# A change to a kernel

A Trainium2 kernel in Tile. Each change is traced through the code before it is run; then its result is given, and at the end why.

## The inputs

From the reference program:

~~~python
D_MODEL = 2048
BATCH = 1
SEQ = 256
DEPTH = 2
HEAD_DIM = 128
N_GROUPS = 4
HEADS_PER_GROUP = D_MODEL // (N_GROUPS * HEAD_DIM)
GROUP_WIDTH = HEADS_PER_GROUP * HEAD_DIM
DIFF_QK_DIM = HEAD_DIM // 2
Q_BLOCK = 128
MOBA_BLOCK = 256
MOBA_TOPK = 3
MOBA_Q_CHUNK = 32
ROPE_THETA = 10000.0
NORM_EPS = 1e-6
DIFF_SUBLN_EPS = 1e-5
FFN_HIDDEN = -(-8 * D_MODEL // (3 * 256)) * 256
SPLIT_SIZES = (GROUP_WIDTH, GROUP_WIDTH, GROUP_WIDTH, HEADS_PER_GROUP,
               GROUP_WIDTH, GROUP_WIDTH, GROUP_WIDTH,
               GROUP_WIDTH, GROUP_WIDTH, GROUP_WIDTH,
               GROUP_WIDTH, GROUP_WIDTH, GROUP_WIDTH)
IN_COLS = sum(SPLIT_SIZES)
kernel_name = 'hybrid_parallel_heads_fox_moba_diff_stickbreak'
_drawn_inputs = setup_inputs
def setup_inputs(seed: int = 0) -> dict:
    key = jax.random.key(seed)
    ks = jax.random.split(key, 16)
    f32 = jnp.float32
    def nrm(k, shape, scale):
        return jax.random.normal(k, shape, f32) * scale
    return {
        'x': nrm(ks[0], (BATCH, SEQ, D_MODEL), 1.0),
        'w_in': nrm(ks[1], (DEPTH, D_MODEL, IN_COLS), D_MODEL ** -0.5),
        'b_fgate': nrm(ks[2], (DEPTH, HEADS_PER_GROUP), 0.1),
        'w_out': nrm(ks[3], (DEPTH, D_MODEL, D_MODEL), D_MODEL ** -0.5),
        'diff_lq1': nrm(ks[4], (DEPTH, DIFF_QK_DIM), 0.1),
        'diff_lk1': nrm(ks[5], (DEPTH, DIFF_QK_DIM), 0.1),
        'diff_lq2': nrm(ks[6], (DEPTH, DIFF_QK_DIM), 0.1),
        'diff_lk2': nrm(ks[7], (DEPTH, DIFF_QK_DIM), 0.1),
        'diff_subln': 1.0 + nrm(ks[8], (DEPTH, HEAD_DIM), 0.02),
        'attn_norm': 1.0 + nrm(ks[9], (DEPTH, D_MODEL), 0.02),
        'w_gate': nrm(ks[10], (DEPTH, D_MODEL, FFN_HIDDEN), D_MODEL ** -0.5),
        'w_up': nrm(ks[11], (DEPTH, D_MODEL, FFN_HIDDEN), D_MODEL ** -0.5),
        'w_down': nrm(ks[12], (DEPTH, FFN_HIDDEN, D_MODEL), FFN_HIDDEN ** -0.5),
        'ffn_norm': 1.0 + nrm(ks[13], (DEPTH, D_MODEL), 0.02),
        'final_norm': 1.0 + nrm(ks[14], (D_MODEL,), 0.02),
    }
def setup_inputs(seed=0):
    import zlib
    import numpy as np
    out = dict(_drawn_inputs(seed))
    spreads = {}
    factors = {'b_fgate': 4.133, 'diff_subln': 5.739, 'ffn_norm': 3.142, 'final_norm': 2.795}
    for name, (base, spread) in spreads.items():
        noise = np.random.default_rng([zlib.crc32(name.encode()), seed]).standard_normal(out[name].shape)
        drawn = base * np.exp(spread * noise) if base else spread * noise
        out[name] = jnp.asarray(drawn.astype(out[name].dtype))
    for name, factor in factors.items():
        out[name] = (out[name] * factor).astype(out[name].dtype)
    return out
~~~

## The kernel

This version passes the check below.

~~~python
import math
from collections import deque
from contextlib import ExitStack
import numpy as np
import concourse.bass as bass
import concourse.tile as tile
from concourse import mybir
from concourse._compat import with_exitstack
F32 = mybir.dt.float32
F32R = mybir.dt.float32r
BF16 = mybir.dt.bfloat16
AF = mybir.ActivationFunctionType
ALU = mybir.AluOpType
AX = mybir.AxisListType.X
PSUM = bass.MemoryType.PSUM
P = 128
D = 2048
S = 256
DEPTH = 2
WARM = 9
NH = 4
HD = 128
GW = NH * HD
NJ = D // P
FFN = 5632
NF = FFN // P
NFP = NF // 2
EPS = 1e-6
SUB_EPS = 1e-5
NEG = -3.0e38
ORDER = ("diff", "moba", "fox", "sb")
COL0 = {"fox": 0, "moba": 3 * GW + NH, "diff": 6 * GW + NH, "sb": 9 * GW + NH}
FG0 = 3 * GW
HEAD0 = {"fox": 0, "moba": 4, "diff": 8, "sb": 12}
def pair_columns(name, which, hp):
    c0 = COL0[name] + (0 if which == "q" else GW) + hp * 2 * HD
    base = c0 + np.arange(2 * HD).reshape(2, HD)
    if name == "moba":
        h = base.reshape(2, 2, 64)
        return h.transpose(1, 0, 2).reshape(-1)
    if name == "diff":
        h = base.reshape(2, 2, 2, 32)
        return h.transpose(2, 0, 1, 3).reshape(-1)
    return base.reshape(-1)
C_COS = {"moba": 0, "diff": 512}
C_ID = 1024
C_ONE = C_ID + P
C_U = C_ONE + P
C_SL = C_U + P
C_KEEP = C_SL + P
C_TRI = C_KEEP
C_NU = C_TRI + P
C_NONE = C_NU + P
C_MQ = C_NONE + P
C_MK = C_MQ + P
C_ALL = C_MK + P
def constants():
    c = np.zeros((P, C_ALL), np.float32)
    pos = np.arange(S, dtype=np.float32)
    for name, dim in (("moba", HD), ("diff", HD // 2)):
        inv = (1.0 / (np.float32(10000.0) ** (np.arange(0, dim, 2, dtype=np.float32) / np.float32(dim)))).astype(np.float32)
        ang = (pos[:, None] * inv[None, :]).astype(np.float32)
        r = P // (dim // 2)
        c[:, C_COS[name]:C_COS[name] + S] = np.tile(np.cos(ang).T, (r, 1))
        c[:, C_COS[name] + S:C_COS[name] + 2 * S] = np.tile(np.sin(ang).T, (r, 1))
    i = np.arange(P)[:, None]
    j = np.arange(P)[None, :]
    for at, m in ((C_ID, i == j), (C_ONE, i == i + 0 * j), (C_U, i > j), (C_TRI, i <= j), (C_SL, i < j)):
        c[:, at:at + P] = m
    c[:, C_NU:C_NU + P] = -1.0 * (i >= j)
    c[:, C_NONE:C_NONE + P] = -1.0
    c[:, C_MQ:C_MQ + P] = np.where(j > i, NEG, 0.0)
    c[:, C_MK:C_MK + P] = np.where(j <= i, NEG, 0.0)
    return c
V_GA, V_GF, V_WF, V_SUB, V_B, V_LAM = 0, 16, 32, 96, 97, 104
V_LAYER = V_LAM + 4 * 64
V_FIN = DEPTH * V_LAYER
V_ALL = V_FIN + 16
def lay_out(inp):
    x_t = np.ascontiguousarray(inp["x"][0].T.reshape(NJ, P, S).transpose(1, 0, 2))
    vec = np.zeros((P, V_ALL), np.float32)
    blocks = np.empty((sum(n for _, _, n in plan()), P, 1024), np.float32)
    at = 0
    def put(w, rows, cols, wide):
        nonlocal at
        m = w[rows][:, cols] if not isinstance(cols, slice) else w[rows, cols]
        k = 1024 // wide
        nb = m.shape[0] // (k * P)
        blocks[at:at + nb] = m.reshape(nb, k, P, wide).transpose(0, 2, 1, 3).reshape(nb, P, 1024)
        at += nb
    every = slice(None)
    for l in range(DEPTH):
        v = vec[:, l * V_LAYER:(l + 1) * V_LAYER]
        v[:, V_GA:V_GA + 16] = inp["attn_norm"][l].reshape(16, P).T
        v[:, V_GF:V_GF + 16] = inp["ffn_norm"][l].reshape(16, P).T
        v[:, V_WF:V_WF + 64] = inp["w_in"][l][:, FG0:FG0 + NH].reshape(16, P, NH).transpose(1, 0, 2).reshape(P, 64)
        v[:, V_SUB] = inp["diff_subln"][l]
        v[:, V_B:V_B + NH] = inp["b_fgate"][l]
        for n, name in enumerate(("diff_lq1", "diff_lk1", "diff_lq2", "diff_lk2")):
            v[:, V_LAM + 64 * n:V_LAM + 64 * (n + 1)] = inp[name][l]
        for kind, what, nb in plan():
            if what[0] != l:
                continue
            if kind == "pair":
                put(inp["w_in"][l], every, pair_columns(*what[1:]), 256)
            elif kind == "v":
                c0 = COL0[what[1]] + 2 * GW
                put(inp["w_in"][l], every, slice(c0, c0 + GW), 512)
            elif kind == "out":
                order = np.concatenate([HEAD0[g] * P + np.arange(GW) for g in ORDER])
                put(inp["w_out"][l], order, np.arange(what[1] * 256, what[1] * 256 + 256), 256)
            elif kind == "ffn":
                c = slice(what[1] * 256, what[1] * 256 + 256)
                for kb in range(4):
                    rows = slice(kb * 512, kb * 512 + 512)
                    put(inp["w_gate"][l], rows, c, 256)
                    put(inp["w_up"][l], rows, c, 256)
            else:
                put(inp["w_down"][l], every, slice(what[1] * 256, what[1] * 256 + 256), 256)
    vec[:, V_FIN:V_FIN + 16] = inp["final_norm"].reshape(16, P).T
    return {"x_t": x_t, "vec": vec, "w": blocks, "consts": constants()}
def plan():
    out = []
    for l in range(DEPTH):
        for g in ORDER:
            pairs = [("pair", (l, g, which, hp), 4) for which in ("q", "k") for hp in range(2)]
            v = [("v", (l, g), 8)]
            out += v + pairs if g == ORDER[0] else pairs + v
        out += [("out", (l, c), 4) for c in range(8)]
        out += [("ffn", (l, c), 8) for c in range(NFP)]
        out += [("down", (l, c), 11) for c in range(8)]
    return out
@with_exitstack
def trunk(ctx: ExitStack, tc: tile.TileContext, x_t, vec, w, consts, y_t):
    nc = tc.nc
    V, A, G, T = nc.vector, nc.scalar, nc.gpsimd, nc.tensor
    cp = ctx.enter_context(tc.tile_pool(name="cp", bufs=1))
    big = ctx.enter_context(tc.tile_pool(name="big", bufs=1))
    wp = ctx.enter_context(tc.tile_pool(name="wp", bufs=3))
    tp = ctx.enter_context(tc.tile_pool(name="tp", bufs=2))
    ps = ctx.enter_context(tc.tile_pool(name="ps", bufs=4, space=PSUM))
    ctx.enter_context(tc.manual_schedule())
    n_blocks = sum(n for _, _, n in plan())
    raws, halves = {}, {}
    RAW, SPLIT = 4, 3
    def load(b):
        raws[b] = wp.tile([P, 1024], F32, name=f"raw{b}", tag="raw", bufs=RAW)
        nc.sync.dma_start(raws[b], w[b])
    def split_parts(b, parts=1):
        raw = raws.pop(b)
        hi = wp.tile([P, 1024], F32R, name=f"hi{b}", tag="hi", bufs=SPLIT)
        lo = wp.tile([P, 1024], F32R, name=f"lo{b}", tag="lo", bufs=SPLIT)
        n = 1024 // parts
        for i in range(parts):
            c = slice(i * n, i * n + n)
            A.activation(hi[:, c], raw[:, c], AF.Copy)
            V.tensor_tensor(lo[:, c], raw[:, c], hi[:, c].bitcast(F32), op=ALU.subtract)
            yield
        halves[b] = (hi, lo)
    def split(b):
        for _ in split_parts(b):
            pass
    vecs = cp.tile([P, V_ALL], F32, name="vecs")
    x_all = big.tile([P, NJ, S], F32, name="x_all")
    xs = [x_all[:, j] for j in range(NJ)]
    con = cp.tile([P, C_KEEP], F32, name="con")
    con_in = big.tile([P, C_ALL - C_KEEP], F32, name="con_in", tag="t13")
    nc.scalar.dma_start(vecs[:, :V_GF], vec[:, :V_GF])
    beside = {b: [(x_all[:, 2 * b:2 * b + 2], x_t[:, 2 * b:2 * b + 2])] for b in range(1, NJ // 2)}
    for b, (to, of, c0, c1) in enumerate([(con, consts, C_ID, C_KEEP), (con, consts, 512, C_ID), (con, consts, 0, 512),
                                          (vecs, vec, V_GF, V_ALL)]):
        beside[NJ // 2 + b] = [(to[:, c0:c1], of[:, c0:c1])]
    beside[NJ // 2 + 4] = [(con_in, consts[:, C_KEEP:])]
    raws[0] = wp.tile([P, 1024], F32, name="raw0", tag="raw", bufs=RAW)
    for j in range(2):
        nc.sync.dma_start(xs[j], x_t[:, j])
        nc.sync.dma_start(raws[0][:, j * 512:j * 512 + 512], w[0][:, j * 512:j * 512 + 512])
    loaded, done_split = 1, 0
    def run_ahead(b):
        nonlocal loaded, done_split
        while done_split < min(b + SPLIT, n_blocks):
            while loaded < min(done_split + RAW, n_blocks):
                for to, of in beside.get(loaded, ()):
                    nc.sync.dma_start(to, of)
                load(loaded)
                loaded += 1
            if done_split < NJ // 2:
                parts = split_parts(done_split, 1 if done_split else 2)
                for j in range(2 * done_split, 2 * done_split + 2):
                    halves_of_x(j, vcol(0, V_GA + j))
                    next(parts, None)
                for _ in parts:
                    pass
            else:
                split(done_split)
            done_split += 1
    def cst(at, n=P):
        return con[:, at:at + n]
    ident = cst(C_ID)
    id_bf = cp.tile([P, P], BF16, name="id_bf")
    mq_bf = cp.tile([P, P], BF16, name="mq_bf")
    mk_bf = cp.tile([P, P], BF16, name="mk_bf")
    con_r = cp.tile([P, 4, P], F32R, name="con_r")
    tri_r, nu_r, none_r, one_r = (con_r[:, n] for n in range(4))
    def vcol(l, at, n=1):
        return vecs[:, l * V_LAYER + at:l * V_LAYER + at + n]
    evacs, background, spare = deque(), deque(), deque()
    def step(queue):
        if queue:
            try:
                next(queue[0])
            except StopIteration:
                queue.popleft()
                return step(queue)
    def tick():
        step(evacs)
        step(background)
        step(spare)
    def finish(steps):
        while True:
            try:
                next(steps)
            except StopIteration as e:
                return e.value
    def drain(queue):
        while queue:
            step(queue)
    xh = {}
    state = {}
    def new_norm():
        state["acc"] = tp.tile([P, S], F32, name="acc", tag="acc", bufs=1)
    def square_sum(j):
        if j == 0:
            A.activation(state["acc"], xs[0], AF.Square)
        else:
            sq = tp.tile([P, S], F32, name="sq", tag="sq")
            A.activation(sq, xs[j], AF.Square)
            G.tensor_tensor(state["acc"], state["acc"], sq, op=ALU.add)
    def halves_of_x(j, gain, E=V):
        xh[j] = big.tile([P, 2 * S], F32R, name=f"xh{j}", tag=f"xh{j}")
        A.activation(xh[j][:, :S], xs[j], AF.Copy, scale=gain)
        E.scalar_tensor_tensor(xh[j][:, S:], xs[j], gain, xh[j][:, :S].bitcast(F32), op0=ALU.mult, op1=ALU.subtract)
    def inv_sqrt(out, v, n):
        t = tp.tile([P, 2, 8], F32, name="isq", tag="isq")
        A.activation(t[:, 0, :n], v, AF.Ln)
        A.activation(t[:, 0, :n], t[:, 0, :n], AF.Exp, scale=-0.5)
        V.tensor_tensor(t[:, 1, :n], t[:, 0, :n], t[:, 0, :n], op=ALU.mult)
        V.tensor_tensor(t[:, 1, :n], t[:, 1, :n], v, op=ALU.mult)
        V.tensor_scalar(t[:, 1, :n], t[:, 1, :n], -0.5, 1.5, op0=ALU.mult, op1=ALU.add)
        V.tensor_tensor(out, t[:, 0, :n], t[:, 1, :n], op=ALU.mult)
    def diag_product(cols):
        diag = tp.tile([P, 2, P], F32, name="diag", tag="diag", bufs=1)
        for t in range(2):
            V.tensor_scalar(diag[:, t], ident, cols[:, t:t + 1], None, op0=ALU.mult)
        yield
        pbc = ps.tile([P, 512], F32, name="pbc", tag="at")
        for t in range(2):
            T.matmul(pbc[:, t * P:(t + 1) * P], cst(C_ONE), diag[:, t], start=t == 0, stop=t == 1)
        return pbc
    def norm_steps():
        acc = state["acc"]
        yield
        pst = ps.tile([P, 512], F32, name="pss", tag="at")
        for t in range(2):
            T.matmul(pst[:, t:t + 1], acc[:, t * P:(t + 1) * P], cst(C_ONE, 1), start=t == 0, stop=t == 1)
        yield
        v = tp.tile([P, 2], F32, name="v", tag="nv")
        V.tensor_scalar(v, pst[:, :2], 1.0 / D, EPS, op0=ALU.mult, op1=ALU.add)
        rcol = tp.tile([P, 2], F32, name="rcol", tag="rcol")
        inv_sqrt(rcol, v, 2)
        pbc = yield from diag_product(rcol)
        rbc = tp.tile([P, S], F32, name="rbc", tag="rbc", bufs=1)
        A.activation(rbc, pbc[:, :S], AF.Copy)
        state["rcol"], state["rbc"] = rcol, rbc
    def attn_norm_steps(l):
        yield from norm_steps()
        rbc = state["rbc"]
        rope = tp.tile([P, 4, S], F32, name="rope", tag="rope", bufs=1)
        for n in range(4):
            V.tensor_tensor(rope[:, n], con[:, n * S:(n + 1) * S], rbc, op=ALU.mult)
        state["rope"] = {"moba": (rope[:, 0], rope[:, 1]), "diff": (rope[:, 2], rope[:, 3])}
    block = 0
    def pair_product(src):
        nonlocal block
        out = ps.tile([P, 2, S], F32, name="pp", tag="mm")
        for kb in range(4):
            run_ahead(block)
            hi, lo = halves.pop(block)
            for kk in range(4):
                k = kb * 4 + kk
                xk = src[k]
                for c in range(2):
                    at = kk * 256 + c * P
                    T.matmul(out[:, c], hi[:, at:at + P], xk[:, S:], start=k == 0 and c == 0, stop=False)
                    T.matmul(out[:, c], lo[:, at:at + P], xk[:, :S], start=False, stop=False)
                    T.matmul(out[:, c], hi[:, at:at + P], xk[:, :S], start=False, stop=k == NJ - 1 and c == 1)
            block += 1
            tick()
        return out
    def v_product():
        nonlocal block
        outs = [ps.tile([P, GW], F32, name=f"pv{t}", tag="mm") for t in range(2)]
        for kb in range(8):
            run_ahead(block)
            hi, lo = halves.pop(block)
            for kk in range(2):
                k = kb * 2 + kk
                wh, wl = hi[:, kk * GW:(kk + 1) * GW], lo[:, kk * GW:(kk + 1) * GW]
                for t in range(2):
                    xhi, xlo = xh[k][:, t * P:(t + 1) * P], xh[k][:, S + t * P:S + (t + 1) * P]
                    T.matmul(outs[t], xlo, wh, start=k == 0, stop=False)
                    T.matmul(outs[t], xhi, wl, start=False, stop=False)
                    T.matmul(outs[t], xhi, wh, start=False, stop=k == NJ - 1)
            block += 1
            tick()
        return outs
    def product(sources, n_b, tags=("mm",), split_halves=True):
        nonlocal block
        outs = [[ps.tile([P, 2 * S], F32, name=f"po{c}", tag=t) for c in range(2)] for t in tags]
        for kb in range(n_b):
            for n in range(len(tags)):
                run_ahead(block)
                hi, lo = halves.pop(block)
                for kk in range(4):
                    k = kb * 4 + kk
                    xk = sources(k)
                    for c in range(2):
                        at = kk * 256 + c * P
                        end = k == 4 * n_b - 1
                        if split_halves:
                            T.matmul(outs[n][c], hi[:, at:at + P], xk, start=k == 0, stop=False)
                            T.matmul(outs[n][c][:, S:], lo[:, at:at + P], xk[:, :S], start=False, stop=end)
                        else:
                            o = outs[n][c][:, :S]
                            T.matmul(o, hi[:, at:at + P], xk[:, S:], start=k == 0, stop=False)
                            T.matmul(o, lo[:, at:at + P], xk[:, :S], start=False, stop=False)
                            T.matmul(o, hi[:, at:at + P], xk[:, :S], start=False, stop=end)
                block += 1
                tick()
        return outs
    heads = {}
    def tmp(n, shape, name, dtype=F32):
        return big.tile(shape, dtype, name=name, tag=f"t{n}")
    def rope_pair(name, out, hp, pp):
        cos, sin = state["rope"][name]
        mc = tp.tile([P, 2, S], F32, name="mc", tag="mc", bufs=1)
        ms = tp.tile([P, 2, S], F32, name="ms", tag="ms", bufs=1)
        V.tensor_tensor(mc, pp, cos[:, None, :].to_broadcast([P, 2, S]), op=ALU.mult)
        V.tensor_tensor(ms, pp, sin[:, None, :].to_broadcast([P, 2, S]), op=ALU.mult)
        n = 64 if name == "moba" else 32
        yield
        for i in range(P // n):
            if i * n == 64:
                yield
            r = slice(i * n, (i + 1) * n)
            h = 2 * hp + i * n // 64
            to = 0 if name == "moba" else 64 * (i % 2)
            V.tensor_tensor(out[to:to + n, h], mc[r, 0], ms[r, 1], op=ALU.subtract)
            V.tensor_tensor(out[to + n:to + 2 * n, h], mc[r, 1], ms[r, 0], op=ALU.add)
    def plain_pair(out, hp, pp, scale):
        rbc = state["rbc"][:, None, :].to_broadcast([P, 2, S])
        if scale is None:
            V.tensor_tensor(out[:, 2 * hp:2 * hp + 2], pp, rbc, op=ALU.mult)
        else:
            V.scalar_tensor_tensor(out[:, 2 * hp:2 * hp + 2], pp, scale, rbc, op0=ALU.mult, op1=ALU.mult)
        yield
    def softmax_steps(scores, scale, p0, p1, rs, pair_scale=None):
        s0, s1 = scores
        mx = tp.tile([P, 8], F32, name="mx", tag="mx")
        n = 4 // len(s0)
        for i, s in enumerate(s0):
            V.tensor_reduce(mx[:, n * i:n * i + n], s, axis=AX, op=ALU.max, negate=True)
        for i in range(2):
            V.tensor_reduce(mx[:, 4 + 2 * i:6 + 2 * i], s1[i], axis=AX, op=ALU.max, negate=True)
        if scale != 1.0:
            V.tensor_scalar(mx, mx, scale, None, op0=ALU.mult)
        yield
        sums = tp.tile([P, 8], F32, name="sums", tag="sums")
        for u in range(4):
            A.activation(p0[:, u], s0[u // n][:, u % n], AF.Exp, bias=mx[:, u:u + 1], scale=scale, accum_out=sums[:, u:u + 1])
        yield
        for u in range(4):
            A.activation(p1[:, u], s1[u // 2][:, u % 2], AF.Exp, bias=mx[:, 4 + u:5 + u], scale=scale,
                         accum_out=sums[:, 4 + u:5 + u])
        yield
        V.reciprocal(rs, sums)
    def transpose_steps(p0, p1, units, t0, t1):
        a = ps.tile([P, 2, S], F32, name="pta", tag="at")
        b = ps.tile([P, 2, P], F32, name="ptb", tag="at")
        for i, u in enumerate(units):
            T.transpose(a[:, i, :P], p0[:, u], ident)
            T.transpose(a[:, i, P:], p1[:, u, :P], ident)
            T.transpose(b[:, i], p1[:, u, P:], ident)
        yield
        A.activation(t0, a, AF.Copy)
        V.tensor_copy(t1, b)
        yield
    def new_mixed(name, hp):
        i = HEAD0[name] // 2 + hp
        return big.tile([P, 2, 2 * S], F32R, name=f"mix{i}", tag=f"m{i}")
    def mixed_done(name, hp, t):
        for c in range(2):
            heads[HEAD0[name] + 2 * hp + c] = t[:, c]
    def wait_for(ready):
        while "v" not in ready:
            yield
        return ready["v"]
    def pv_steps(name, t0, t1, ready):
        v = yield from wait_for(ready)
        outs = []
        for hp in range(2):
            o = ps.tile([P, 2, S], F32, name="po", tag="at")
            for i in range(2):
                h = 2 * hp + i
                T.matmul(o[:, i], v[:, 0, h * P:(h + 1) * P], t0[:, h], start=i == 0, stop=False)
                T.matmul(o[:, i, P:], v[:, 1, h * P:(h + 1) * P], t1[:, h], start=False, stop=i == 1)
            outs.append(o)
        yield
        for hp, o in enumerate(outs):
            m = new_mixed(name, hp)
            A.activation(m[:, :, :S], o, AF.Copy)
            V.tensor_tensor(m[:, :, S:], o, m[:, :, :S].bitcast(F32), op=ALU.subtract)
            mixed_done(name, hp, m)
        yield
    def gate_steps(l):
        for _ in range(22):
            yield
        acc = big.tile([P, NH, S], F32, name="gacc", tag="m6")
        wf = tp.tile([P, NJ, NH], F32, name="wf", tag="wf", bufs=1)
        V.tensor_tensor(wf, vcol(l, V_WF, 64).rearrange("p (j h) -> p j h", h=NH),
                        vcol(l, V_GA, 16)[:, :, None].to_broadcast([P, NJ, NH]), op=ALU.mult)
        yield
        for j in range(NJ):
            for i in range(2):
                h, g = i, 2 + i
                if j == 0:
                    V.tensor_scalar(acc[:, h], xs[j], wf[:, j, h:h + 1], None, op0=ALU.mult)
                    G.tensor_scalar(acc[:, g], xs[j], wf[:, j, g:g + 1], None, op0=ALU.mult)
                else:
                    V.scalar_tensor_tensor(acc[:, h], xs[j], wf[:, j, h:h + 1], acc[:, h], op0=ALU.mult, op1=ALU.add)
                    t = tp.tile([P, S], F32, name="gt", tag="gt", bufs=1)
                    G.tensor_scalar(t, xs[j], wf[:, j, g:g + 1], None, op0=ALU.mult)
                    G.tensor_tensor(acc[:, g], acc[:, g], t, op=ALU.add)
                yield
        state["gate", l] = acc
    def gate_end_steps(l):
        while ("gate", l) not in state:
            yield
        acc = state["gate", l]
        pf = ps.tile([P, 2, 256], F32, name="pf", tag="at")
        for t in range(2):
            for h in range(NH):
                T.matmul(pf[:, t, h:h + 1], acc[:, h, t * P:(t + 1) * P], cst(C_ONE, 1), start=t == 0 and h == 0,
                         stop=t == 1 and h == NH - 1)
        yield
        f = tp.tile([P, 2, NH], F32, name="f", tag="f", bufs=1)
        e = tp.tile([P, 2, NH], F32, name="e", tag="e", bufs=1)
        for t in range(2):
            V.scalar_tensor_tensor(f[:, t], pf[:, t, :NH], state["rcol"][:, t:t + 1], vcol(l, V_B, NH),
                                   op0=ALU.mult, op1=ALU.add)
        A.activation(e, f, AF.Abs)
        A.activation(e, e, AF.Exp, scale=-1.0)
        A.activation(e, e, AF.Ln, bias=1.0)
        yield
        ls = tp.tile([P, 2, NH], F32, name="ls", tag="ls", bufs=1)
        V.scalar_tensor_tensor(ls, f, 0.0, e, op0=ALU.min, op1=ALU.subtract)
        hi = tp.tile([P, 2, NH], F32R, name="ls_hi", tag="ls_hi", bufs=1)
        V.tensor_copy(hi, ls)
        V.tensor_tensor(ls, ls, hi.bitcast(F32), op=ALU.subtract)
        return hi.bitcast(F32), ls
    def fox_steps(l, q, k, ready):
        ls = yield from gate_end_steps(l)
        p0, p1 = tmp(7, [P, 4, P], "p0"), tmp(6, [P, 4, S], "p1")
        t0, t1 = tmp(10, [P, 4, S], "t0"), tmp(11, [P, 4, P], "t1")
        d0 = tmp(12, [P, 2, NH, P], "d0", F32R)
        d1 = [tmp(t, [P, NH, S], f"d1{t}", F32R) for t in (13, 8)]
        for i in range(2):
            for h in range(NH):
                V.tensor_scalar(d0[:, i, h], cst(C_U), ls[i][:, 0, h:h + 1], None, op0=ALU.mult)
                V.tensor_scalar(d1[i][:, h], cst(C_ONE, S), ls[i][:, 1, h:h + 1], None, op0=ALU.mult)
            yield
        s0 = ps.tile([P, NH, P], F32, name="s0", tag="at")
        for h in range(NH):
            T.matmul(s0[:, h], q[:, h, :P], k[:, h, :P], start=h == 0, stop=False)
        for i in range(2):
            T.matmul(s0, tri_r, d0[:, i], start=False, stop=False)
        for h in range(NH):
            T.matmul(s0[:, h], id_bf, mq_bf, start=False, stop=h == NH - 1)
        yield
        s1 = []
        for n in range(2):
            s = ps.tile([P, 2, S], F32, name=f"s1{n}", tag="at")
            of = slice(2 * n, 2 * n + 2)
            for c in range(2):
                T.matmul(s[:, c], q[:, 2 * n + c, P:], k[:, 2 * n + c], start=c == 0, stop=False)
            for i in range(2):
                T.matmul(s[:, :, :P], one_r, d0[:, i, of], start=False, stop=False)
                T.matmul(s, tri_r, d1[i][:, of], start=False, stop=False)
            for c in range(2):
                T.matmul(s[:, c, P:], id_bf, mq_bf, start=False, stop=c == 1)
            s1.append(s)
            yield
        rs = tp.tile([P, 8], F32, name="rs", tag="rs")
        yield from softmax_steps(([s0], s1), 1.0, p0, p1, rs)
        yield from finish_softmax("fox", p0, p1, rs, t0, t1, ready)
    def finish_softmax(name, p0, p1, rs, t0, t1, ready):
        for u in range(4):
            V.tensor_scalar(p0[:, u], p0[:, u], rs[:, u:u + 1], None, op0=ALU.mult)
            V.tensor_scalar(p1[:, u], p1[:, u], rs[:, 4 + u:5 + u], None, op0=ALU.mult)
        yield
        for hp in range(2):
            yield from transpose_steps(p0, p1, (2 * hp, 2 * hp + 1), t0[:, 2 * hp:2 * hp + 2], t1[:, 2 * hp:2 * hp + 2])
        yield from pv_steps(name, t0, t1, ready)
    def moba_steps(l, q, k, ready):
        p0, p1 = tmp(7, [P, 4, P], "p0"), tmp(6, [P, 4, S], "p1")
        t0, t1 = tmp(10, [P, 4, S], "t0"), tmp(11, [P, 4, P], "t1")
        scores = yield from score_steps([(q[:, h], k[:, h]) for h in range(NH)], 1)
        rs = tp.tile([P, 8], F32, name="rs", tag="rs")
        yield from softmax_steps(scores, HD ** -0.5, p0, p1, rs)
        yield from finish_softmax("moba", p0, p1, rs, t0, t1, ready)
    def score_steps(units, banks):
        n = 4 // banks
        s0, s1 = [], []
        for i in range(banks):
            s = ps.tile([P, n, P], F32, name=f"s0{i}", tag="at")
            for c in range(n):
                qu, ku = units[n * i + c]
                T.matmul(s[:, c], qu[:, :P], ku[:, :P], start=c == 0, stop=False)
            for c in range(n):
                T.matmul(s[:, c], id_bf, mq_bf, start=False, stop=c == n - 1)
            s0.append(s)
        yield
        for i in range(2):
            s = ps.tile([P, 2, S], F32, name=f"s1{i}", tag="at")
            for c in range(2):
                qu, ku = units[2 * i + c]
                T.matmul(s[:, c], qu[:, P:], ku, start=c == 0, stop=False)
            for c in range(2):
                T.matmul(s[:, c, P:], id_bf, mq_bf, start=False, stop=c == 1)
            s1.append(s)
        yield
        return s0, s1
    def diff_steps(l, q, k, ready):
        t0, t1 = tmp(10, [P, 4, S], "t0"), tmp(11, [P, 4, P], "t1")
        nlam = state["nlam", l]
        for hp in range(2):
            p0, p1 = tmp(7 + 2 * hp, [P, 4, P], f"p0{hp}"), tmp(6 + 2 * hp, [P, 4, S], f"p1{hp}")
            units = [(q[s * 64:(s + 1) * 64, h], k[s * 64:(s + 1) * 64, h]) for s in range(2) for h in (2 * hp, 2 * hp + 1)]
            scores = yield from score_steps(units, 2)
            rs = tp.tile([P, 8], F32, name="rs", tag="rs")
            yield from softmax_steps(scores, (HD // 2) ** -0.5, p0, p1, rs)
            second = rs.rearrange("p (t s h) -> p t s h", t=2, s=2)[:, :, 1]
            V.tensor_scalar(second, second, nlam, None, op0=ALU.mult)
            for i in range(2):
                for pt, o in ((p0, 0), (p1, 4)):
                    V.tensor_scalar(pt[:, i], pt[:, i], rs[:, o + i:o + i + 1], None, op0=ALU.mult)
                    V.scalar_tensor_tensor(pt[:, i], pt[:, 2 + i], rs[:, o + 2 + i:o + 3 + i], pt[:, i],
                                           op0=ALU.mult, op1=ALU.add)
            yield
            yield
            yield from transpose_steps(p0, p1, (0, 1), t0[:, 2 * hp:2 * hp + 2], t1[:, 2 * hp:2 * hp + 2])
        v = yield from wait_for(ready)
        os_ = tmp(12, [P, 2, NH, P], "os")
        sq = tmp(13, [P, 2, NH, P], "osq")
        ss = tp.tile([P, 2, NH], F32, name="ss", tag="ss")
        po = []
        for t in range(2):
            o = ps.tile([P, NH, P], F32, name=f"on{t}", tag="at")
            for h in range(NH):
                vh = [v[:, c, h * P:(h + 1) * P] for c in range(2)]
                T.matmul(o[:, h], t0[:, h, t * P:(t + 1) * P], vh[0], start=h == 0, stop=t == 0 and h == NH - 1)
                if t:
                    T.matmul(o[:, h], t1[:, h], vh[1], start=False, stop=h == NH - 1)
            po.append(o)
        yield
        for t in range(2):
            A.activation(sq[:, t], po[t], AF.Square)
            V.tensor_reduce(ss[:, t], sq[:, t], axis=AX, op=ALU.add)
        yield
        V.tensor_scalar(ss, ss, 1.0 / HD, SUB_EPS, op0=ALU.mult, op1=ALU.add)
        ro = tp.tile([P, 2, NH], F32, name="ro", tag="ro")
        inv_sqrt(ro.rearrange("p t h -> p (t h)"), ss.rearrange("p t h -> p (t h)"), 8)
        yield
        for t in range(2):
            V.tensor_tensor(os_[:, t], po[t], ro[:, t, :, None].to_broadcast([P, NH, P]), op=ALU.mult)
        yield
        gs = state["gsub", l]
        for hp in range(2):
            o = ps.tile([P, 2, S], F32, name="ot", tag="at")
            for i in range(2):
                for t in range(2):
                    T.transpose(o[:, i, t * P:(t + 1) * P], os_[:, t, 2 * hp + i], ident)
            m = new_mixed("diff", hp)
            yield
            A.activation(m[:, :, :S], o, AF.Copy, scale=gs)
            V.scalar_tensor_tensor(m[:, :, S:], o, gs, m[:, :, :S].bitcast(F32), op0=ALU.mult, op1=ALU.subtract)
            mixed_done("diff", hp, m)
            yield
    def sb_steps(l, q, k, ready):
        e0, e1 = tmp(6, [P, 4, S], "e0"), tmp(7, [P, 4, P], "e1")
        n0, n1 = tmp(8, [P, 4, S], "n0"), tmp(9, [P, 4, P], "n1")
        t0, t1 = tmp(10, [P, 4, S], "t0"), tmp(11, [P, 4, P], "t1")
        z0 = []
        for i in range(2):
            z = ps.tile([P, 2, S], F32, name=f"z{i}", tag="at")
            for c in range(2):
                h = 2 * i + c
                T.matmul(z[:, c], k[:, h, :P], q[:, h], start=c == 0, stop=c == 1)
            z0.append(z)
        z1 = ps.tile([P, 4, P], F32, name="z1", tag="at")
        for h in range(NH):
            T.matmul(z1[:, h], k[:, h, P:], q[:, h, P:], start=h == 0, stop=h == NH - 1)
        yield
        for i in range(2):
            A.activation(e0[:, 2 * i:2 * i + 2], z0[i], AF.Abs)
        A.activation(e1, z1, AF.Abs)
        yield
        A.activation(e0, e0, AF.Exp, scale=-1.0)
        A.activation(e1, e1, AF.Exp, scale=-1.0)
        A.activation(e0, e0, AF.Ln, bias=1.0)
        A.activation(e1, e1, AF.Ln, bias=1.0)
        yield
        for i in range(2):
            V.scalar_tensor_tensor(n0[:, 2 * i:2 * i + 2], z0[i], 0.0, e0[:, 2 * i:2 * i + 2], op0=ALU.max, op1=ALU.add)
        V.scalar_tensor_tensor(n1, z1, 0.0, e1, op0=ALU.max, op1=ALU.add)
        strict = cst(C_SL)[:, None, :].to_broadcast([P, NH, P])
        V.tensor_tensor(n0[:, :, :P], n0[:, :, :P], strict, op=ALU.mult)
        V.tensor_tensor(n1, n1, strict, op=ALU.mult)
        yield
        h0, h1 = tmp(12, [P, 4, S], "h0", F32R), tmp(13, [P, 4, P], "h1", F32R)
        l0, l1 = tmp(6, [P, 4, S], "l0", F32R), tmp(7, [P, 4, P], "l1", F32R)
        for hi, lo, full in ((h0, l0, n0), (h1, l1, n1)):
            A.activation(hi, full, AF.Copy)
            V.tensor_tensor(lo, full, hi.bitcast(F32), op=ALU.subtract)
        yield
        yield
        for i in range(2):
            of = slice(2 * i, 2 * i + 2)
            for a, b in ((h0, h1), (l0, l1)):
                T.matmul(z0[i], nu_r, a[:, of], start=False, stop=False, skip_group_check=True)
                T.matmul(z0[i][:, :, P:], none_r, b[:, of], start=False, stop=False, skip_group_check=True)
            for c in range(2):
                T.matmul(z0[i][:, c, :P], id_bf, mk_bf, start=False, stop=c == 1, skip_group_check=True)
        for b in (h1, l1):
            T.matmul(z1, nu_r, b, start=False, stop=False, skip_group_check=True)
        for h in range(NH):
            T.matmul(z1[:, h], id_bf, mk_bf, start=False, stop=h == NH - 1, skip_group_check=True)
        yield
        for i in range(2):
            A.activation(t0[:, 2 * i:2 * i + 2], z0[i], AF.Exp)
        A.activation(t1, z1, AF.Exp)
        yield
        yield from pv_steps("sb", t0, t1, ready)
    STEPS = {"fox": fox_steps, "moba": moba_steps, "diff": diff_steps, "sb": sb_steps}
    def setup_steps():
        while loaded < 16:
            yield
        V.tensor_copy(id_bf, ident)
        V.tensor_copy(mq_bf, con_in[:, C_MQ - C_KEEP:C_MQ - C_KEEP + P])
        V.tensor_copy(mk_bf, con_in[:, C_MK - C_KEEP:C_MK - C_KEEP + P])
        A.activation(con_r[:, :3], con_in[:, :3 * P].rearrange("p (n c) -> p n c", n=3), AF.Copy)
        A.activation(one_r, cst(C_ONE), AF.Copy)
        yield
        e = tp.tile([P, DEPTH, 2], F32, name="le", tag="le", bufs=1)
        for l in range(DEPTH):
            lv = vcol(l, V_LAM, 256).rearrange("p (a b d) -> p a b d", a=2, b=2)
            pr = tp.tile([P, 2, 64], F32, name="pr", tag="pr", bufs=1)
            V.tensor_tensor(pr, lv[:, :, 0], lv[:, :, 1], op=ALU.mult)
            V.tensor_reduce(e[:, l], pr, axis=AX, op=ALU.add)
        yield
        A.activation(e, e, AF.Exp)
        yield
        for l in range(DEPTH):
            init = 0.8 - 0.6 * math.exp(-0.3 * l)
            nl = cp.tile([P, 1], F32, name=f"nlam{l}")
            V.tensor_tensor(nl, e[:, l, 1:2], e[:, l, 0:1], op=ALU.subtract)
            V.tensor_scalar(nl, nl, -init, None, op0=ALU.add)
            state["nlam", l] = nl
            gs = cp.tile([P, 1], F32, name=f"gsub{l}")
            V.tensor_scalar(gs, vcol(l, V_SUB), 1.0 - init, None, op0=ALU.mult)
            state["gsub", l] = gs
        yield
    def first_squares():
        for j in range(NJ):
            square_sum(j)
            if j % 2:
                yield
    def attention(l):
        if l == 0:
            evacs.append(first_squares())
        evacs.append(attn_norm_steps(l))
        for n, name in enumerate(ORDER):
            at = 3 * (n % 2)
            qk = {"q": tmp(at, [P, NH, S], "q"), "k": tmp(at + 1, [P, NH, S], "k")}
            vt = tmp(at + 2, [P, 2, GW], "v")
            ready = {}
            def v_part():
                outs = v_product()
                if n:
                    drain(evacs)
                evacs.append(v_steps(vt, outs, ready))
                if n:
                    drain(evacs)
            def pairs():
                for which in ("q", "k"):
                    for hp in range(2):
                        pp = pair_product(xh)
                        if name in ("moba", "diff"):
                            evacs.append(rope_pair(name, qk[which], hp, pp))
                        else:
                            evacs.append(plain_pair(qk[which], hp, pp, HD ** -0.5 if which == "q" else None))
                evacs.append(mark(ready))
            if n == 0:
                if l == 0:
                    background.append(setup_steps())
                spare.append(gate_steps(l))
                v_part()
                pairs()
                background.append(group_steps(l, name, qk, ready))
            else:
                pairs()
                background.append(group_steps(l, name, qk, ready))
                v_part()
    def v_steps(vt, outs, ready):
        for t in range(2):
            A.activation(vt[:, t], outs[t], AF.Copy, scale=state["rcol"][:, t:t + 1])
        ready["v"] = vt
        yield
    def mark(ready):
        ready["qk"] = True
        yield
    def group_steps(l, name, qk, ready):
        while "qk" not in ready:
            yield
        yield from STEPS[name](l, qk["q"], qk["k"], ready)
    def add_to_x(j, po, gain):
        t = tp.tile([P, S], F32, name="xt", tag="g")
        V.tensor_tensor(t, xs[j], po[:, S:], op=ALU.add)
        V.tensor_tensor(xs[j], t, po[:, :S], op=ALU.add)
        if gain is not None:
            halves_of_x(j, gain)
        square_sum(j)
        if gain is None:
            A.activation(xs[j], xs[j], AF.Copy, scale=vecs[:, V_FIN + j:V_FIN + j + 1])
        yield
    def out_projection(l):
        order = [HEAD0[g] + h for g in ORDER for h in range(NH)]
        new_norm()
        def source(k):
            if order[k] not in heads:
                drain(background)
            return heads[order[k]]
        for c in range(8):
            [po] = product(source, 4)
            for i in range(2):
                j = 2 * c + i
                evacs.append(add_to_x(j, po[i], vcol(l, V_GF + j)))
        heads.clear()
    def ffn(l):
        act = {}
        def act_steps(c, gates, ups):
            rbc = state["rbc"]
            a = big.tile([P, 2, 2 * S], F32R, name=f"act{c}", tag=f"m{c}" if c < 8 else f"t{c - 8}")
            for i in range(2):
                g = tp.tile([P, S], F32, name="g", tag="g")
                u = tp.tile([P, S], F32, name="u", tag="u")
                for src, dst in ((gates[i], g), (ups[i], u)):
                    A.activation(dst, src[:, S:], AF.Copy)
                    V.tensor_tensor(dst, src[:, :S], dst, op=ALU.add)
                    V.tensor_tensor(dst, dst, rbc, op=ALU.mult)
                yield
                A.activation(g, g, AF.Silu)
                V.tensor_tensor(u, u, g, op=ALU.mult)
                A.activation(a[:, i, :S], u, AF.Copy)
                V.tensor_tensor(a[:, i, S:], u, a[:, i, :S].bitcast(F32), op=ALU.subtract)
                act[2 * c + i] = a[:, i]
                yield
        def source(k):
            if k not in act:
                drain(evacs)
            return act[k]
        evacs.append(norm_steps())
        for c in range(NFP):
            gates, ups = product(lambda k: xh[k], 4, ("mm", "at"))
            evacs.append(act_steps(c, gates, ups))
        new_norm()
        last = l + 1 == DEPTH
        for c in range(7 if last else 8):
            if last and c == 6:
                A.activation(tp.tile([P, 1], F32, name="pre", tag="pre", bufs=1), cst(C_ONE, 1), AF.Sqrt)
            [po] = product(source, 11)
            for i in range(2):
                j = 2 * c + i
                evacs.append(add_to_x(j, po[i], None if last else vcol(l + 1, V_GA + j)))
        if last:
            final_norm(product(source, 11, split_halves=False)[0])
    def final_norm(po):
        drain(evacs)
        sums = ps.tile([P, 2], F32, name="sums_ps", tag="at")
        def add(sq, first, last):
            for t in range(2):
                T.matmul(sums[:, t:t + 1], sq[:, t * P:(t + 1) * P], cst(C_ONE, 1), start=first and t == 0,
                         stop=last and t == 1)
        add(state["acc"], True, False)
        for i in range(2):
            j = NJ - 2 + i
            V.tensor_tensor(xs[j], xs[j], po[i][:, :S], op=ALU.add)
            sq = tp.tile([P, S], F32, name="sq", tag="sq")
            A.activation(sq, xs[j], AF.Square)
            add(sq, False, i == 1)
        v = tp.tile([P, 2], F32, name="v", tag="nv")
        V.tensor_scalar(v, sums, 1.0 / D, EPS, op0=ALU.mult, op1=ALU.add)
        r = tp.tile([P, 2, 2], F32, name="rf", tag="rf", bufs=1)
        A.activation(r[:, 0], v, AF.Sqrt)
        for j in range(NJ - 2, NJ):
            A.activation(xs[j], xs[j], AF.Copy, scale=vecs[:, V_FIN + j:V_FIN + j + 1])
        V.reciprocal(r[:, 0], r[:, 0])
        V.tensor_tensor(r[:, 1], r[:, 0], r[:, 0], op=ALU.mult)
        V.scalar_tensor_tensor(r[:, 1], r[:, 1], -0.5, v, op0=ALU.mult, op1=ALU.mult)
        V.scalar_tensor_tensor(r[:, 0], r[:, 1], 1.5, r[:, 0], op0=ALU.add, op1=ALU.mult)
        pbc = finish(diag_product(r[:, 0]))
        rbc = tp.tile([P, S], F32, name="rbc", tag="rbc", bufs=1)
        A.activation(rbc, pbc[:, :S], AF.Copy)
        at = 0
        for n in (1, 1, 2, 2, 2, 2, 1, 1):
            for j in range(at, at + n):
                V.tensor_tensor(xs[j], xs[j], pbc[:, :S], op=ALU.mult)
            nc.sync.dma_start(y_t[:, at:at + n], x_all[:, at:at + n])
            at += n
        for j in range(at, NJ, 2):
            for i in range(2):
                G.tensor_tensor(xs[j + i], xs[j + i], rbc, op=ALU.mult)
            nc.scalar.dma_start(y_t[:, j:j + 2], x_all[:, j:j + 2])
    zero = tp.tile([P, 2 * S], BF16, name="zero", tag="g")
    pre = tp.tile([P, 1], F32, name="pre", tag="pre", bufs=1)
    G.memset(pre, 0.0)
    A.activation(pre, pre, AF.Copy)
    V.memset(zero, 0.0)
    pz = ps.tile([P, 2 * S], F32, name="pz", tag="at")
    for n in range(WARM):
        T.matmul(pz, zero[:, :P], zero, start=n == 0, stop=n == WARM - 1)
    new_norm()
    for l in range(DEPTH):
        attention(l)
        out_projection(l)
        ffn(l)
def kernel(**inputs):
    import concourse.bacc as bacc
    from concourse.bass_utils import run_bass_kernel_spmd
    nc = bacc.Bacc("TRN2", target_bir_lowering=False, num_devices=1)
    arrays = lay_out({k: np.asarray(v) for k, v in inputs.items()})
    args = [nc.dram_tensor(n, a.shape, F32, kind="ExternalInput").ap() for n, a in arrays.items()]
    y = nc.dram_tensor("y_t", (P, NJ, S), F32, kind="ExternalOutput").ap()
    with tile.TileContext(nc) as tc:
        trunk(tc, *args, y)
    r = run_bass_kernel_spmd(nc, [arrays], core_ids=[0])
    got = r.results[0]["y_t"]
    return np.ascontiguousarray(got.transpose(1, 0, 2).reshape(D, S).T)[None]
~~~

## The check

Each version is built for the chip and then run in the instruction-level simulator with its race detector on. The run must end, and the outputs must be finite and agree with the reference within bounds. A version can fail by a data race, a semaphore race, a deadlock, NaN or inf, wrong values, a read of memory that it has not written, or a refusal by the build. The simulator fills memory that was never written with NaN and refuses most reads of bytes that still belong to an earlier tile. Tile gives a tile its slot at its first write; tiles of one tag take their slots in the order in which the code first writes them, while other ready work may be reordered; a deadlock over slots is found when the kernel is built. The race detector takes semaphore waits and drains, with what follows from them, as order. Queue order serves between TensorE's matmuls and transposes, except in the row-tile case below; on another engine it does not order a compute instruction's write after an earlier compute instruction's read, whatever the distance. It also counts as data races, when nothing orders them, two engines on one PSUM bank and 32-partition quadrant, reads included; two matmuls from different row tiles of one tiling mode into one bank and quadrant; and two Pool instructions in which different Q7 cores both read or both write the same 16 partitions, the cores being counted from each operand's start partition. A wait on an engine's compute instruction covers its earlier compute instructions. Most reads of SBUF or PSUM bytes last written under another tensor's name are refused, padding included.

## Change 1, to the kernel above

~~~diff
--- before.py
+++ after.py
@@ -108,7 +108,7 @@
                 put(inp["w_in"][l], every, slice(c0, c0 + GW), 512)
             elif kind == "out":
                 order = np.concatenate([HEAD0[g] * P + np.arange(GW) for g in ORDER])
-                put(inp["w_out"][l], order, np.arange(what[1] * 256, what[1] * 256 + 256), 256)
+                put(inp["w_out"][l], order[what[2] * 512:what[2] * 512 + 512], np.arange(what[1] * 256, what[1] * 256 + 256), 256)
             elif kind == "ffn":
                 c = slice(what[1] * 256, what[1] * 256 + 256)
                 for kb in range(4):
@@ -119,6 +119,8 @@
                 put(inp["w_down"][l], every, slice(what[1] * 256, what[1] * 256 + 256), 256)
     vec[:, V_FIN:V_FIN + 16] = inp["final_norm"].reshape(16, P).T
     return {"x_t": x_t, "vec": vec, "w": blocks, "consts": constants()}
+OUT_ORDER = [(c, kb) for c in range(2) for kb in range(3)] + [(0, 3), (1, 3)]
+OUT_ORDER += [(c, kb) for c in range(2, 8) for kb in range(4)]
 def plan():
     out = []
     for l in range(DEPTH):
@@ -126,7 +128,7 @@
             pairs = [("pair", (l, g, which, hp), 4) for which in ("q", "k") for hp in range(2)]
             v = [("v", (l, g), 8)]
             out += v + pairs if g == ORDER[0] else pairs + v
-        out += [("out", (l, c), 4) for c in range(8)]
+        out += [("out", (l, c, kb), 1) for c, kb in OUT_ORDER]
         out += [("ffn", (l, c), 8) for c in range(NFP)]
         out += [("down", (l, c), 11) for c in range(8)]
     return out
@@ -314,29 +316,32 @@
             block += 1
             tick()
         return outs
-    def product(sources, n_b, tags=("mm",), split_halves=True):
+    def product(sources, n_b, tags=("mm",), order=None, split_halves=True, done=None):
         nonlocal block
-        outs = [[ps.tile([P, 2 * S], F32, name=f"po{c}", tag=t) for c in range(2)] for t in tags]
-        for kb in range(n_b):
-            for n in range(len(tags)):
-                run_ahead(block)
-                hi, lo = halves.pop(block)
-                for kk in range(4):
-                    k = kb * 4 + kk
-                    xk = sources(k)
-                    for c in range(2):
-                        at = kk * 256 + c * P
-                        end = k == 4 * n_b - 1
-                        if split_halves:
-                            T.matmul(outs[n][c], hi[:, at:at + P], xk, start=k == 0, stop=False)
-                            T.matmul(outs[n][c][:, S:], lo[:, at:at + P], xk[:, :S], start=False, stop=end)
-                        else:
-                            o = outs[n][c][:, :S]
-                            T.matmul(o, hi[:, at:at + P], xk[:, S:], start=k == 0, stop=False)
-                            T.matmul(o, lo[:, at:at + P], xk[:, :S], start=False, stop=False)
-                            T.matmul(o, hi[:, at:at + P], xk[:, :S], start=False, stop=end)
-                block += 1
-                tick()
+        outs = [None] * len(tags)
+        for n, kb in order or [(n, kb) for kb in range(n_b) for n in range(len(tags))]:
+            if kb == 0:
+                outs[n] = [ps.tile([P, 2 * S], F32, name=f"po{c}", tag=tags[n]) for c in range(2)]
+            run_ahead(block)
+            hi, lo = halves.pop(block)
+            for kk in range(4):
+                k = kb * 4 + kk
+                xk = sources(k)
+                for c in range(2):
+                    at = kk * 256 + c * P
+                    end = k == 4 * n_b - 1
+                    if split_halves:
+                        T.matmul(outs[n][c], hi[:, at:at + P], xk, start=k == 0, stop=False)
+                        T.matmul(outs[n][c][:, S:], lo[:, at:at + P], xk[:, :S], start=False, stop=end)
+                    else:
+                        o = outs[n][c][:, :S]
+                        T.matmul(o, hi[:, at:at + P], xk[:, S:], start=k == 0, stop=False)
+                        T.matmul(o, lo[:, at:at + P], xk[:, :S], start=False, stop=False)
+                        T.matmul(o, hi[:, at:at + P], xk[:, :S], start=False, stop=end)
+            block += 1
+            if done and kb == n_b - 1:
+                done(n, outs[n])
+            tick()
         return outs
     heads = {}
     def tmp(n, shape, name, dtype=F32):
@@ -617,6 +622,7 @@
         yield
         A.activation(e0, e0, AF.Exp, scale=-1.0)
         A.activation(e1, e1, AF.Exp, scale=-1.0)
+        yield
         A.activation(e0, e0, AF.Ln, bias=1.0)
         A.activation(e1, e1, AF.Ln, bias=1.0)
         yield
@@ -750,11 +756,14 @@
             if order[k] not in heads:
                 drain(background)
             return heads[order[k]]
-        for c in range(8):
-            [po] = product(source, 4)
+        def evacuate(c, po):
             for i in range(2):
                 j = 2 * c + i
                 evacs.append(add_to_x(j, po[i], vcol(l, V_GF + j)))
+        product(source, 4, ("mm", "mm"), OUT_ORDER[:8], done=evacuate)
+        step(evacs)
+        for c in range(2, 8):
+            evacuate(c, product(source, 4)[0])
         heads.clear()
     def ffn(l):
         act = {}
~~~

### Trace

1. The diff, in order.
 - `lay_out`, kind "out": rows become `order[what[2] * 512:what[2] * 512 + 512]`, writing `blocks`.
 - `OUT_ORDER`: a module list of (c, kb) pairs.
 - `plan`: "out" entries become `(l, c, kb)` with count 1.
 - `product`: gains `order` and `done`; PSUM tiles of tags "mm"/"at" are made at `kb == 0`, and `done` runs before `tick()`.
 - `sb_steps`: one more `yield` between the Exp and Ln of `e0`/`e1` (tags t6, t7).
 - `out_projection`: c=0 and c=1 share one `product` with tags ("mm","mm"); then an explicit `step(evacs)`, then c=2..7.

2. Block packing. `put` takes m of shape 512 x 256, wide=256, k=4, so nb = 512/(4*128) = 1, equal to the plan's count 1. `m.reshape(1, 4, P, 256).transpose(0, 2, 1, 3)` puts row kk*128+p at column kk*256, which matches `at = kk * 256 + c * P`. The old block kb of chunk c held rows `order[kb*512 ...]`, the same 512 rows. Contents agree; only the sequence changes.

3. Count. `OUT_ORDER` has 2*3 + 2 + 6*4 = 32 entries, equal to the old 8*4. The test `what[0] != l` still sees l first. `n_blocks` is unchanged, so the `down` and `ffn` offsets stay put.

4. Does consumption follow the same sequence? The packed order is (0,0),(0,1),(0,2),(1,0),(1,1),(1,2),(0,3),(1,3), then (2,0)..(7,3). The first `product` iterates `OUT_ORDER[:8]` with n=c, taking one block per trip. Each later call with one tag uses the default list (0,0)..(0,3), which is chunk c, kb 0..3. Block i is therefore the one expected at i, the last being (7,3).

5. Default order in the other callers. For the FFN, tags ("mm","at") give `[(n, kb) for kb in range(n_b) for n in range(len(tags))]` = (0,0),(1,0),(0,1),..., the old nesting. The "at" pair is now created after the first trip's tick. Could that change its slot? A slot is given at first write, and the first write was already in trip (1,0), after that tick. The sequence of first writes is the same. The final call uses `split_halves=False` by keyword, and `[0]` returns its pair.

6. PSUM accumulation of two open chunks. c=0 owns two "mm" tiles and c=1 two more, each [P,512] F32, one full bank of 2 KiB. Could the `start` at (1,0) clear c=0's written bits? The Trainium skill's PSUM page says the clear covers the bank being written and its quadrants; these four tiles are four banks, so c=0's partial sums survive until (0,3). For every tile k=0 is written first and k=15 last, so `start=k == 0` and `end` fall correctly. The `lo` matmul on `[:, S:]` accumulates after the hi matmul has written those columns.

7. Slots at entry. "mm" has 4 slots. The last users are the sb group's pair tiles and `pv0`, `pv1`. In `v_part` for n=3, `drain(evacs)` runs before and after `v_steps` is appended, so every reader has been issued before `out_projection`. The four new tiles wait on nothing later in program order.

8. Slots when c=2 begins. Trip (0,3): `done` appends ax0, ax1; the tick runs ax0 to its yield. Trip (1,3): `done` appends ax2, ax3; the tick finishes ax0 and, since `step` recurses after StopIteration, runs ax1. The explicit `step(evacs)` finishes ax1 and runs ax2. c=2 needs the two slots of c=0, whose readers ax0 and ax1 are both issued: satisfied. At the end of c=2's first trip the tick runs ax3. c=3 needs c=1's two slots, readers ax2 and ax3: issued. Middle case: c=4 needs c=2's slots; ax4, ax5 run on c=3's first two ticks. c=7 needs c=5's, and ax10, ax11 ran during c=6. No "mm" write precedes the issue of the reader that frees it, so no slot cycle forms.

9. Head availability. Sources 0..11 are diff, moba, fox, and 12..15 are sb, first touched at (0,3) after six ticks instead of three. If any head is missing, `drain(background)` runs. Could it spin for ever in `gate_end_steps`? The gate generator takes about 22+1+32 spare steps, and attention gives 4*(8+16) = 96 ticks, so `state["gate", l]` exists. sb's `ready["v"]` was set by the drain in step 7.

10. Drain while c=1 is open. The sb code uses only "at" banks: z0 (2), z1 (1), then two `po` tiles. The fourth slot serves the first `po`; the second takes a z0 slot whose Exp reads are issued beforehand. No evacuation in this stretch takes an "at" tile, so c=1's open banks are untouched.

11. The extra `yield`. Between Exp and Ln of `e0` other work may be issued: block splits and `v_product` matmuls. Does any write t6 or t7? Background generators run one at a time from the queue head, `gacc` is in m6, and the FFN's `act` tiles on t tags come only after sb has finished through `source`. Nothing touches `e0` or z0.

12. x, acc and xh. Could the earlier ax0 overwrite something still needed? It writes `xs[0]`, `xh0` and `acc`. The readers of the old `xh` are the attention products, all issued, and the gate work has ended. Out projection reads `heads`, not `xh`. `new_norm()` precedes, and the queue keeps ax0 first, so `square_sum(0)` initialises `acc` before any add. ax0 reads `po[0]` after its last matmul while TensorE writes other banks.

13. Exit state. After c=7 the queue holds ax14, ax15 as before, then `norm_steps`. `xh[12..15]` are read at kb=3, after six FFN ticks, with ax14 and ax15 already run on the first two.

14. Weighing. No fault emerged. The riskiest new access is c=2's first write into c=0's banks; the ticks at (0,3) and (1,3) issue ax0 and ax1 before it, and bank separation closes the accumulation question. The forecast is a pass.

Verdict before the run: it passes the check (chance of passing: 95 in 100).

### Result

The version passed the check.

## Why change 1 passed

A near version deadlocked:

~~~text
DeadlockException: Deadlock detected!
Tile po1_3667 (needed by I-3676, InstMatmult from kernel.py::334) is waiting for a slot of tag 'mm' of pool 'ps' (bufs=4); all of that tag's slots are held by po0_3548, po0_3666, po1_3450, po1_3549.
Tile raw111_3728 (needed by I-3729, InstDMACopy from kernel.py::150) is waiting for a slot of tag 'raw' of pool 'wp' (bufs=4); all of that tag's slots are held by raw107_3622, raw108_3644, raw109_3668, raw110_3697.
Tile hi107_3699 (needed by I-3701, InstActivation from kernel.py::158) is waiting for a slot of tag 'hi' of pool 'wp' (bufs=3); all of that tag's slots are held by hi104_3624, hi105_3646, hi106_3670.
[cut]
~~~

From that version to this one:

~~~diff
--- before.py
+++ after.py
@@ -317,5 +317,5 @@
             tick()
         return outs
-    def product(sources, n_b, tags=("mm",), order=None, split_halves=True):
+    def product(sources, n_b, tags=("mm",), order=None, split_halves=True, done=None):
         nonlocal block
         outs = [None] * len(tags)
@@ -340,4 +340,6 @@
                         T.matmul(o, hi[:, at:at + P], xk[:, :S], start=False, stop=end)
             block += 1
+            if done and kb == n_b - 1:
+                done(n, outs[n])
             tick()
         return outs
@@ -755,11 +757,12 @@
                 drain(background)
             return heads[order[k]]
-        c = 0
-        while c < 8:
-            n = 1 if c else 2
-            pos = product(source, 4, ("mm",) * n, OUT_ORDER[:8] if n == 2 else None)
-            for j in range(2 * c, 2 * (c + n)):
-                evacs.append(add_to_x(j, pos[j // 2 - c][j % 2], vcol(l, V_GF + j)))
-            c += n
+        def evacuate(c, po):
+            for i in range(2):
+                j = 2 * c + i
+                evacs.append(add_to_x(j, po[i], vcol(l, V_GF + j)))
+        product(source, 4, ("mm", "mm"), OUT_ORDER[:8], done=evacuate)
+        step(evacs)
+        for c in range(2, 8):
+            evacuate(c, product(source, 4)[0])
         heads.clear()
     def ffn(l):
~~~

The tight spot is the start of chunk 2. Chunks 0 and 1 now hold all four `mm` slots together, and chunk 2's first matmuls need both chunk 0 slots. `done(n, outs[n])` runs before `tick()`, so the tick after (0,3) issues `add_to_x` for j=0 and the tick after (1,3) issues j=1. `step(evacs)` then issues j=2, and both chunk 0 readers precede chunk 2's matmuls.

The near version appended all four evacuations only after the last tick of the joint product. Its message has `po1_3667` waiting while `po1_3450`, `po0_3548` and `po1_3549` stay held. By the order of the numbers these are likely chunk 0's second tile and chunk 1's pair. `po0_3666` did get a slot, likely because j=0's Vector reads come at the tick after block 104, ahead of the next split. The reads for j=1 come one tick later, behind block 107's `lo` subtract. That subtract needs `hi107_3699`, which waits for a slot among `hi104_3624` to `hi106_3670`, and the stuck matmuls still read `hi104`.

The deciding rule comes from the task's account of Tile and from the message: a slot must come free through work that does not itself wait behind the write needing it.

The trace in hindsight. The forecast was right. Step 8 decided it, running the evacuation queue by hand through (0,3), (1,3), `step(evacs)` and chunk 2's first tick. Step 7 supports it, since `drain(evacs)` in `v_part` leaves the queue empty beforehand. The recounts hold: 32 entries in `OUT_ORDER`, 96 attention ticks, about 55 gate steps, and six ticks before xh[12..15] are read. The pass settles the slot order, the reordered weight blocks and the extra `yield` in the simulator; a chip run is not run. The pass shows that step 8's condition, both readers issued before the write, is enough. The near version suggests that it is stricter than needed: `po0_3666` likely got its slot from a reader coded after its matmul.

To carry over. When two accumulation chunks are opened together and fill every slot of a PSUM tag, list the ticks between queueing each evacuation and the next chunk's first matmul, and check that no needed reader sits behind a weight split that waits for that matmul.
